# A change to a kernel

A Trainium2 kernel in Tile. Each change is traced through the code before it is run; then its result is given, and at the end why.

## The inputs

From the reference program:

~~~python
D_MODEL = 2048
BATCH = 1
SEQ = 256
DEPTH = 2
N_EVEN = (DEPTH + 1) // 2
N_ODD = DEPTH // 2
SSD_WIDTH = D_MODEL
SSD_HEAD_DIM = 64
SSD_HEADS = SSD_WIDTH // SSD_HEAD_DIM
SSD_GROUPS = 4
SSD_STATE = 128
SSD_CONV = 4
SSD_CHUNK = 256
SSD_CONV_DIM = SSD_WIDTH + 2 * SSD_GROUPS * SSD_STATE
ATT_HEADS = 16
ATT_HEAD_DIM = 128
ATT_WIDTH = ATT_HEADS * ATT_HEAD_DIM
MOBA_BLOCK = 256
MOBA_TOPK = 3
MOBA_Q_CHUNK = 64
ROPE_THETA = 500000.0
ROPE_DIM = ATT_HEAD_DIM // 4
_Z_END = SSD_WIDTH
_XBC_END = _Z_END + SSD_CONV_DIM
_DT_END = _XBC_END + SSD_HEADS
_Q_END = _DT_END + ATT_WIDTH
_K_END = _Q_END + ATT_WIDTH
_V_END = _K_END + ATT_WIDTH
IN0_WIDTH = _V_END + ATT_WIDTH
SPLITS0 = (_Z_END, _XBC_END, _DT_END, _Q_END, _K_END, _V_END)
MIX0_WIDTH = SSD_WIDTH + ATT_WIDTH
S5_WIDTH = D_MODEL
S5_GROUP = 16
S5_GROUPS = S5_WIDTH // S5_GROUP
S5_STATE = 64
S5_SCAN_CHUNK = 128
S5_C_STD = 0.5
DEEPNORM_ALPHA = (2 * DEPTH) ** 0.25
DEEPNORM_BETA = (8 * DEPTH) ** -0.25
~~~

The reference program's inputs, by name, type and shape:

~~~text
x: float32 [1, 256, 2048]
in0_w: float32 [1, 2048, 13344]
conv_w: float32 [1, 4, 3072]
conv_b: float32 [1, 3072]
dt_bias: float32 [1, 32]
a_log: float32 [1, 32]
ssd_d: float32 [1, 32]
ssd_norm_g: float32 [1, 2048]
out0_w: float32 [1, 4096, 2048]
in1_w: float32 [1, 2048, 4096]
s5_lam_re: float32 [1, 128, 64]
s5_lam_im: float32 [1, 128, 64]
s5_log_dt: float32 [1, 128]
s5_b_re: float32 [1, 128, 64, 16]
s5_b_im: float32 [1, 128, 64, 16]
s5_c_re: float32 [1, 128, 16, 64]
s5_c_im: float32 [1, 128, 16, 64]
s5_d: float32 [1, 2048]
glu_w: float32 [1, 2048, 4096]
out1_w: float32 [1, 2048, 2048]
ln_g: float32 [2, 2048]
ln_b: float32 [2, 2048]
~~~

## The kernel

This version passes the check below. Parts that the changes do not touch are left out, as marked.

~~~python
import math
from collections import deque
from contextlib import ExitStack
import numpy as np
import concourse.bass as bass
from concourse import mybir
F32 = mybir.dt.float32
F32R = mybir.dt.float32r
AF = mybir.ActivationFunctionType
OP = mybir.AluOpType
PSUM = bass.MemoryType.PSUM
DRAM = bass.MemoryType.DRAM
P = 128
S = 256
D = 2048
KT = D // P
UK = 2
CU = KT // UK
# ... lines 19 to 25 stand in the diff
NEG = -1e30
SCALE = 128.0 ** -0.5
MAGIC = 12582912.0
PI_C1 = 6.28125
PI_C2 = float(np.float16(2 * math.pi - PI_C1))
PI_C3 = 2 * math.pi - PI_C1 - PI_C2
PI_LIM = 3.1415925
SLOT = np.array([[8 * (q // 4) + 4 * (q % 2) + 2 * ((q // 2 % 2) ^ h) + q // 2 % 2 for q in range(64)] for h in range(2)])
DUP = np.concatenate([SLOT[:, 4 * b : 4 * b + 4].reshape(-1) for b in range(16)])
GORDER = [16 * h + p + 8 * i for h in range(8) for p in range(8) for i in range(2)]
CONST = {}
PARAM = {}
def _fields(table, spec):
    at = 0
    for name, n in spec:
        table[name] = (at, at + n)
        at += n
    return at
NCONST = _fields(CONST, [("ident", 128), ("causal", 256), ("tril", 128), ("smask", 4),
# ... lines 45 to 74 left out
def _blocks(w0, w1, order):
    w0, w1 = (w.reshape(KT // 2, 2, P, 512)[order] for w in (w0, w1))
    pairs = [[w0[:, 0], w1[:, 1]], [w0[:, 1], w1[:, 0]]]
    return np.stack([np.concatenate(p, 2) for p in pairs], 1).reshape(-1, P, UK * 512)
def _layout(inp):
# ... lines 80 to 83 left out
    a["xt"] = np.ascontiguousarray(x.T.reshape(KT, P, S).transpose(1, 0, 2))
    a["xn"] = np.ascontiguousarray(x.reshape(2, P, 4, 512).transpose(2, 1, 0, 3))
    w = f["in0_w"][0]
    z, xs, b, c, dt = w[:, :2048], w[:, 2048:4096], w[:, 4096:4608], w[:, 4608:5120], w[:, 5120:5152]
    q, k, v, g = (w[:, 5152 + 2048 * i : 7200 + 2048 * i] for i in range(4))
    perm = np.concatenate([np.r_[0:16, 32:48, 16:32, 48:128] + 128 * h for h in range(16)])
    q, k = q[:, perm], k[:, perm]
    a["wdt"] = np.ascontiguousarray(dt.reshape(KT, P, 32).transpose(1, 0, 2))
    cols = [_chunk(b)] + [_chunk4(m) for m in (c, xs, z)]
    for h in range(4):
        cols += [(_chunk if i == 2 else _chunk4)(m[:, 512 * h : 512 * h + 512]) for i, m in enumerate((q, k, v, g))]
    a["wi0"] = np.concatenate(cols, 0)
    w = f["out0_w"][0].reshape(32, P, D)
    order = list(range(16, 28)) + list(range(16)) + list(range(28, 32))
    tail = list(range(16, 32)) + list(range(16))
    a["wo0"] = np.concatenate([_chunk(w[tail if c == 3 else order, :, 512 * c : 512 * c + 512].reshape(4096, 512)) for c in range(4)], 0)
    w = f["in1_w"][0]
    a["wi1"] = np.concatenate([_chunk(w[:, :512]), _chunk4(w[:, 512:2048]), _chunk(w[:, 2048:])], 0)
    gw = f["glu_w"][0]
# ... lines 103 to 109 stand in the diff
    pr = np.zeros((P, NPARAM), np.float32)
    def put(name, m):
        lo, hi = PARAM[name]
        pr[: m.shape[0], lo:hi] = m.reshape(m.shape[0], -1)
    ft = list(range(16, 24)) + list(range(16))
    put("convw", f["conv_w"][0].T.reshape(24, P, 4)[ft].transpose(1, 0, 2))
    put("convb", f["conv_b"][0].reshape(24, P)[ft].T)
    put("normg", f["ssd_norm_g"][0].reshape(16, P).T)
    put("ln0g", f["ln_g"][0].reshape(16, P).T)
    put("ln0b", f["ln_b"][0].reshape(16, P).T)
    put("ssdd", np.broadcast_to(f["ssd_d"][0], (P, 32)))
    put("dtb", f["dt_bias"][0][:, None])
    put("alog", f["a_log"][0][:, None])
    def two(m):
        m = np.broadcast_to(m, (128, 64))[GORDER]
        dup = np.concatenate([m[DUP].T, m[DUP].T], 0)
        nat = m.reshape(64, 2, 64).transpose(1, 0, 2).reshape(P, 64)
        pair = m[SLOT].transpose(0, 2, 1).reshape(P, 64)
        return np.concatenate([dup, nat, pair], 1)
# ... lines 129 to 141 left out
def trunk(tc, io, out):
    nc = tc.nc
    V, A, G, T = nc.vector, nc.scalar, nc.gpsimd, nc.tensor
# ... lines 145 to 148 left out
    with ExitStack() as top:
        enter = top.enter_context
        cst = enter(tc.tile_pool(name="cst", bufs=1))
        slot = enter(tc.tile_pool(name="slot", bufs=1))
        st = enter(tc.tile_pool(name="st", bufs=4))
        main = enter(tc.tile_pool(name="main", bufs=1, space=PSUM))
        dram = enter(tc.tile_pool(name="dram", bufs=1, space=DRAM))
        ct = cst.tile([P, NCONST], F32, name="consts")
        pt = cst.tile([P, NPARAM], F32, name="params")
        def C(name):
            lo, hi = CONST[name]
            return ct[:, lo:hi]
        def PR(name):
            lo, hi = PARAM[name]
            return pt[:, lo:hi]
        ident = C("ident")
        def aux():
            return auxp.tile([P, 512], F32, tag="aux", name=nm("aux"))
        def big(tag, shape, dt=F32):
            return slot.tile(shape, dt, tag=tag, name=nm(tag))
        units = []
        for name in ("wi0", "wo0", "wi1", "wglu", "wo1"):
            units += [io[name][i] for i in range(io[name].shape[0])]
        ready = {}
        special = {}
        nsplit = [0]
        early = {}
# ... lines 176 to 181 stand in the diff
            pin = ExitStack()
            if engine in line:
                pin.enter_context(tc.issue_after(line[engine].ins))
            return pin
        def chained(engine, f, *args, **kw):
            with inline(engine):
                ins = f(*args, **kw)
            line[engine] = ins
            return ins
        def split_high(n, raw, wh):
            with inline(A):
                ins = A.activation(wh, raw, AF.Copy)
            if A in line:
                line[A] = ins
            return ins
        def split(n, raw, wh, wl, high=None):
            high = high or split_high(n, raw, wh)
            with inline(V):
                low = V.tensor_tensor(wl, raw, wh.bitcast(F32), op=OP.subtract)
# ... lines 201 to 213 left out
                raw = st.tile([P, UK, 512], F32, tag="raw", name=nm("raw"))
# ... lines 215 to 241 left out
        def run(job):
            with ExitStack() as pin:
                for ins in splits.get(min(unit[0] + 2, nsplit[0] - 1), ()):
                    pin.enter_context(tc.issue_after(ins.ins))
                job()
        def pump(left):
            n = -(-len(jobs) // max(left, 1))
            for _ in range(n):
                run(jobs.popleft())
            if back:
                goal[1] += len(back) / max(goal[0] - unit[0], 1)
            while back and goal[1] >= 1.0:
                run(back.popleft())
                goal[1] -= 1.0
        def drain():
            while jobs:
                run(jobs.popleft())
        def finish():
            while back:
                run(back.popleft())
            goal[1] = 0.0
        def banks():
            turnno[0] += 1
            return [main.tile([P, 512], F32, tag=f"m{turnno[0] % 2}{o}", name=nm("main")) for o in range(2)]
        def xmm(ps, o, wpair, j, hk, start, stop, cs=slice(0, 2 * S), acc=None):
            (xh, xl), k = hk
# ... lines 268 to 275 stand in the diff
            if 0 in terms:
                T.matmul(ps[o].rearrange("p (a n) -> p a n", a=2), wh[:, j, sl], x2[:, :, k, :], start=start, stop=False,
                         skip_group_check=True)
            if 1 in terms:
                T.matmul(ps[o][:, 0:S], wl[:, j, sl], x2[:, 0, k, :], start=False, stop=stop, skip_group_check=True)
        def quads(t):
            return t.rearrange("p k (j n) -> p (k j) n", n=S)
        def product_pairs(hl, wide=None):
            ps = wide or banks()
            nu = CU if wide else CU // 2
            for u in range(nu):
                split_to(unit[0] + 3)
                wpair = ready.pop(unit[0])
                if not wide:
                    wpair = [quads(t) for t in wpair]
                nj, last = 2 if wide else 4, u == nu - 1
                steps = [(j, o) for j in range(nj) for o in range(len(ps))]
                if last:
                    steps = [(j, o) for o in range(len(ps)) for j in range(nj)]
                with inline(T):
                    for part in ([steps[:nj], steps[nj:]] if last else [steps]):
                        for terms, (j, o) in [(t, s) for t in ((0,), (1,)) for s in part]:
                            pairmm(ps, wpair, j, o, hl(u * nj + j), u == 0 and j == 0, last and j == nj - 1, terms)
# ... lines 299 to 304 left out
        def wmm(ps, u, nu, hl, wpair, late=None):
# ... lines 306 to 310 left out
            for terms in ((0, 2), (1,)) if late else ((0, 1, 2),):
                if late and terms == (1,):
                    late()
                for j, o in steps:
                    first, end = u == 0 and j == 0, u == nu - 1 and j == UK - 1
                    (xh, xl), k = hl(u * UK + j)
                    sl = slice(o * P, o * P + P)
                    for i in terms:
                        l, r = ((wh, xh), (wh, xl), (wl, xh))[i]
                        T.matmul(pv[o // 2][:, o % 2, :], l[:, j, sl], r[:, k, :],
                                 start=first and i == 0 and o % 2 == 0, stop=end and i == 2 and o % 2 == 1,
                                 skip_group_check=True)
        def product(kind, hl, nu=CU, prelude=None, late=None):
            ps = banks()
            for u in range(nu):
# ... lines 326 to 331 left out
                else:
                    last = u == nu - 1
                    steps = [(j, o) for o in range(2) for j in range(UK)] if last else [(j, o) for j in range(UK) for o in range(2)]
                    for j, o in steps:
                        xmm(ps, o, wpair, j, hl(u * UK + j), u == 0 and j == 0, last and j == UK - 1)
# ... lines 337 to 339 left out
        def product_pair(hl, between, after):
            pss = [banks(), banks()]
            for lo, hi in ((0, CU - 2), (CU - 2, CU)):
                for n, ps in enumerate(pss):
                    for u in range(lo, hi):
                        split_to(unit[0] + 3)
                        wpair = ready.pop(unit[0])
                        for j in range(UK):
                            for o in range(2):
                                xmm(ps, o, wpair, j, hl(u * UK + j), u == 0 and j == 0, u == CU - 1 and j == UK - 1)
                        unit[0] += 1
                        pump(hi - 1 - u)
                    if hi == CU:
# ... lines 353 to 355 left out
        def product_apart(hl, nu, nk, after, mid=None, spare=None):
# ... lines 357 to 367 left out
            for o in range(2):
                parted = 2 if spare and o == 1 else 0
                for i in range(nk - parted):
                    split_to(min(base + i + 3, base + nk + 3))
                    u = nu - nk + i
                    with ExitStack() as pin:
                        if mid and o == 1 and i == nk - 2:
                            pin.enter_context(tc.issue_after(mid().ins))
# ... lines 376 to 378 left out
                if parted:
# ... lines 380 to 382 left out
                    for cs, acc in ((slice(0, S), None), (slice(S, 2 * S), part)):
                        for u, j in steps:
                            xmm(ps, o, ready[base + u - nu + nk], j, hl(u * UK + j), acc is not None and (u, j) == steps[0],
                                (u, j) == steps[-1], cs, acc)
# ... lines 387 to 393 left out
        def transpose4(dst, srcs):
            for i, s in enumerate(srcs):
                end = T.transpose(dst[:, i * P : i * P + P], s, ident)
            return end
# ... lines 398 to 401 left out
        def warm(n, z=idle):
            px, m = aux(), min(z.shape[1], P)
            for i in range(n):
                T.matmul(px[:m, 0 : z.shape[1]], z[:, 0:m], z, start=i == 0, stop=i == n - 1)
# ... lines 406 to 415 left out
        auxp = ax.enter_context(tc.tile_pool(name="auxp", bufs=4, space=PSUM))
        with ExitStack() as l0:
            wk = l0.enter_context(tc.tile_pool(name="wk", bufs=1))
            pp = l0.enter_context(tc.tile_pool(name="pp", bufs=1))
            def a4(shape, dt=F32):
                return wk.tile(shape, dt, tag="a4", bufs=6, name=nm("a4"))
            def b3(shape):
                return wk.tile(shape, F32, tag="b3", bufs=4, name=nm("b3"))
            def c2(shape):
                return wk.tile(shape, F32, tag="c2", bufs=3, name=nm("c2"))
# ... lines 426 to 436 left out
            for i in range(1, CU):
# ... lines 438 to 451 left out
            def dt_mm():
                wdt = a4([P, KT, 32])
                nc.sync.dma_start(wdt, io["wdt"])
                wdp = wk.tile([P, KT, 64], F32R, tag="a4", bufs=6, name="wdp")
# ... lines 456 to 458 left out
                for k in range(KT):
                    T.matmul(pdt, wdp[:, k, :], xh[:, k, :], start=k == 0, stop=False, skip_group_check=True)
                    T.matmul(pdt[:32], wdp[:, k, 0:32], xl[:, k, :], start=False, stop=k == KT - 1, skip_group_check=True)
# ... lines 462 to 465 left out
            def dt_jobs():
# ... lines 467 to 503 left out
                def turn():
                    sx, na, e, r = h["d"]
                    u, w2, pl, dtv = h["e"]
                    px = aux()
                    for t in range(2):
                        T.transpose(px[:, t * 32 : t * 32 + 32], dtv[:, t * P : t * P + P], ident[:32, :32])
                        T.transpose(px[:, 64 + t * 32 : 96 + t * 32], r[:, t * P : t * P + P], ident[:32, :32])
                    A.activation(dts.rearrange("p t h -> p (t h)"), px[:, 0:64], AF.Copy)
                    A.activation(cums.rearrange("p t h -> p (t h)"), px[:, 64:128], AF.Copy)
# ... lines 513 to 515 left out
            def conv_jobs(ps, ft, f0, acc):
                def tap(f, p):
                    def go():
                        src = c2([P, S])
                        joined(src, p)
                        A.activation(acc[:, f, :], src, AF.Identity, bias=cb[:, ft + f : ft + f + 1], scale=cw[:, ft + f, 3:4])
                        for k in (2, 1, 0):
                            sh = 3 - k
                            V.scalar_tensor_tensor(acc[:, f, sh:], src[:, : S - sh], cw[:, ft + f, k : k + 1], acc[:, f, sh:],
                                                   op0=OP.mult, op1=OP.add)
                    return go
                jobs.extend([tap(f0 + o, p) for o, p in enumerate(ps)])
            def silu_job(dst, acc):
                jobs.append(lambda: A.activation(dst, acc, AF.Silu))
            bT = a4([P, 4, S])
            cT = a4([P, 4, S])
            acc = a4([P, 4, S])
            conv_jobs(product_pairs(xpair, [aux() for _ in range(4)]), 0, 0, acc)
            silu_job(bT, acc)
            jobs.append(dt_mm)
            with tc.issue_after(lastraw[0].ins):
                nc.sync.dma_start(ct, io["consts"])
            dts_todo = deque(dt_jobs())
            acc = a4([P, 4, S])
            for i in range(2):
                conv_jobs(product_pairs(xpair), 4, 2 * i, acc)
                if i == 0:
                    jobs.append(dts_todo.popleft())
            silu_job(cT, acc)
            fmem = cf0[:, 1, :]
            cbm = fmem[:, 0:1536].rearrange("p (g n) -> p g n", g=4)
            def cb_job(gs):
                def go():
                    pxs = [aux() for g in gs]
                    for px, g in zip(pxs, gs):
                        T.matmul(px[:, 0:256], bT[:, g, 0:P], cT[:, g, :], start=True, stop=True)
                        T.matmul(px[:, 256:384], bT[:, g, P:S], cT[:, g, P:S], start=True, stop=True)
                    for px, g in zip(pxs, gs):
                        V.tensor_tensor(cbm[:, g, 0:128], px[:, 0:128], C("tril"), op=OP.mult)
                        A.activation(cbm[:, g, 128:256], px[:, 128:256], AF.Copy)
                        V.tensor_tensor(cbm[:, g, 256:384], px[:, 256:384], C("tril"), op=OP.mult)
# ... lines 557 to 596 left out
            def table_jobs():
# ... lines 598 to 602 left out
                def parts():
# ... lines 604 to 649 left out
                return [parts, norms, parts2, weights, power(1, 0, 0), power(2, 1, 0), signed] + [qpower(i) for i in (3, 2, 1, 0)]
            turns = []
            def phasor_job(b):
                def go():
                    with tc.issue_after(turns[-1].ins):
                        phasors(b)
                return go
            def phasors(b):
                sl = slice(4 * b, 4 * b + 4)
                cs, p0, p1 = (c2([P, 2, 4, 64]) for _ in range(3))
                G.memset(cs[:, 0, :, 0:1], 1.0)
                G.memset(cs[:, 1, :, 0:1], 0.0)
                for i in range(2):
                    G.tensor_copy(cs[:, i, :, 1], phi[:, i, sl])
                n = 1
                while n < 64:
                    m = min(n, 63 - n)
                    for i, p in enumerate((p0, p1)):
                        G.tensor_tensor(p[:, :, :, 0:m], cs[:, :, :, 1 : m + 1],
                                        cs[:, i, :, n : n + 1].unsqueeze(1).to_broadcast([P, 2, 4, m]), op=OP.mult)
                    G.tensor_tensor(cs[:, 0, :, n + 1 : n + 1 + m], p0[:, 0, :, 0:m], p1[:, 1, :, 0:m], op=OP.subtract)
                    G.tensor_tensor(cs[:, 1, :, n + 1 : n + 1 + m], p0[:, 1, :, 0:m], p1[:, 0, :, 0:m], op=OP.add)
                    n *= 2
                nc.gpsimd.dma_start(wb[b][:, 1280:1792].rearrange("p (a n) -> p a n", a=2), cs.rearrange("p a q c -> p a (q c)"))
            pend = []
            def block_jobs(b):
                h = {}
                gs = slice(8 * b, 8 * b + 8)
                def bars():
                    with tc.issue_after(lastraw[0].ins):
                        loads()
                    wides()
                def loads():
                    bc = h["bc"] = pp.tile([P, 4, 8, 16], F32, tag="bc", name=nm("bc"))
                    nc.sync.dma_start(bc.rearrange("p a g m -> p (a g m)"), io["s5bc"][b].rearrange("p a g m -> p (a g m)"))
                    bt = h["bt"] = pp.tile([P, 2, 4, 64], F32, tag="bt", bufs=2, name=nm("bt"))
                    nc.sync.dma_start(bt.rearrange("p r a n -> p (r a n)"), io["s5bt"][b])
                    lt = h["lt"] = pp.tile([P, 4, 2, 64], F32, tag="lt", bufs=2, name=nm("lt"))
# ... lines 688 to 691 left out
                def wides():
                    bc = h["bc"]
                    bb = h["bb"] = pp.tile([P, 8, 16, 4], F32, tag="bb", bufs=2, name=nm("bb"))
# ... lines 695 to 700 left out
                def fcs():
                    bc = h["bc"]
                    ft = h["ft"] = pp.tile([P, 8, 16, 4], F32, tag="ft", bufs=2, name=nm("ft"))
# ... lines 704 to 710 left out
                def ets():
# ... lines 712 to 714 left out
                    for r, dst in enumerate((et, te)):
# ... lines 716 to 723 left out
                def pes():
                    pk = hk["pk"] = aux()
                    for n, d in enumerate((pend.pop(), h)):
# ... lines 727 to 751 left out
            with tc.issue_after(lastraw[0].ins):
# ... lines 753 to 757 left out
            goal[0] = unit[0] + 4 * CU
            xs = cf0[:, 0, :].rearrange("p (t n) -> p t n", t=2)
            held = deque()
            def xs_jobs(j):
                xT, acc = a4([P, 4, S]), a4([P, 4, S])
                for i in range(2):
                    conv_jobs(product_pairs(xpair), 8 + 4 * j, 2 * i, acc)
                silu_job(xT, acc)
# ... lines 766 to 781 left out
            def head_jobs(k):
# ... lines 783 to 807 left out
                def apply():
                    y = d["y"] = aux()
                    for at, n in ((0, 256), (256, 128)):
                        for p in range(2):
                            for i in range(2):
                                h = 2 * (k - 1 + p) + i
                                yo = y[64 * i : 64 * i + 64, p * S + (256 - n) : p * S + S]
                                T.matmul(yo, xs[:, at // 256, 64 * h : 64 * h + 64], d[p][:, i, at : at + n],
                                         start=at == 0 and p == 0, stop=at > 0 and p == 1, skip_group_check=True)
# ... lines 817 to 833 left out
            def rms_job():
                px = aux()[:, 0:S]
                T.matmul(px, ones, ssq, start=True, stop=True)
                V.tensor_scalar(ssq, px, 1.0 / D, EPS, op0=OP.mult, op1=OP.add)
# ... lines 838 to 850 left out
            for j in range(4):
# ... lines 852 to 854 left out
                if j == 0:
                    jobs.extend(held)
                    goal[0] = unit[0] + 6 * CU
# ... lines 858 to 875 left out
            def attn_jobs(g, qT, kT, v, sg):
                for hp in range(2):
                    hold = {}
                    def score(i, hp=hp, hold=hold):
                        def go():
                            h = 2 * hp + i
                            if i == 0:
                                hold["sn"] = b3([P, 2, 384])
                                hold["mx"] = wk.tile([P, 4], F32, tag="mx", bufs=2, name=nm("mx"))
                                hold["sm"] = wk.tile([P, 4], F32, tag="sm", bufs=2, name=nm("sm"))
                            sn, mx, sm = hold["sn"], hold["mx"], hold["sm"]
                            px = aux()
                            T.matmul(px[:, 0:128], qT[:, h, 0:P], kT[:, h, 0:P], start=True, stop=True)
                            T.matmul(px[:, 128:384], qT[:, h, P:S], kT[:, h, :], start=True, stop=True)
                            m0, m1 = mx[:, 2 * i : 2 * i + 1], mx[:, 2 * i + 1 : 2 * i + 2]
                            V.tensor_tensor_reduce(out=sn[:, i, 0:128], in0=px[:, 0:128], in1=C("causal")[:, 128:256], scale=-SCALE,
                                                   scalar=-NEG, op0=OP.add, op1=OP.min, accum_out=m0)
                            V.tensor_tensor_reduce(out=sn[:, i, 128:384], in0=px[:, 128:384], in1=C("causal"), scale=-SCALE,
# ... lines 894 to 912 left out
                    def pv(hp=hp, hold=hold):
                        pT = hold["pT"]
                        px = aux()
                        for i in range(2):
                            h = 2 * hp + i
                            hs = slice(h * P, h * P + P)
                            po = px[:, i * S : i * S + S]
# ... lines 920 to 927 left out
                        V.tensor_tensor(sv, px.rearrange("p (i n) -> p i n", i=2), sv, op=OP.mult)
# ... lines 929 to 931 left out
            for g in range(4):
# ... lines 933 to 939 left out
                if g == 0:
# ... lines 941 to 945 left out
                    goal[0] = unit[0] + 13 * CU + 6 * CU
# ... lines 947 to 977 left out
            ps = product("x", mixhl, 2 * CU, prelude=lambda u: drain() if u == 4 else None)
            x1[0] = big("D", [P, 2, D])
            jobs.append(lambda ps=ps: res0(a4([P, 2, 512]), ps, 0, (0, 1)))
            for j in range(1, 3):
                ps = product("x", mixhl, 2 * CU)
# ... lines 983 to 993 left out
        with ExitStack() as lt:
            tp = lt.enter_context(tc.tile_pool(name="tp", bufs=1))
            keep[0], keep[1] = tp, range(unit[0] + 2 * CU - NKEEP, unit[0] + 2 * CU)
# ... lines 997 to 1003 left out
            def turn(t, f0):
# ... lines 1005 to 1007 left out
                px = tail[t, f0] = aux()
                with inline(T):
                    end = line[T] = transpose4(px, [x1n[:, t, f * P : f * P + P] for f in range(f0, f0 + 4)])
                return end
            def shifted(t, f0, engine=A):
                px = tail[t, f0]
                vt = tail[t, f0] = tp.tile([P, 4, P], F32, tag="vt", bufs=2, name=nm("vt"))
                for i in range(4):
                    f = f0 + i
                    g, b = PR("ln0g")[:, f : f + 1], PR("ln0b")[:, f : f + 1]
                    if engine is V:
                        chained(V, V.tensor_scalar, vt[:, i, :], px[:, i * P : i * P + P], g, b, op0=OP.mult, op1=OP.add)
                    else:
                        chained(A, A.activation, vt[:, i, :], px[:, i * P : i * P + P], AF.Identity, bias=b, scale=g)
            def parted(t, f0):
                pv = tail[t, f0].rearrange("p f (c s) -> p f s c", s=4)
                hv, lv = (x1t[n][:, f0 : f0 + 4, P * t : P * t + P].rearrange("p f (s c) -> p f s c", s=4) for n in "hl")
                chained(A, A.activation, hv, pv, AF.Copy)
                return lambda: chained(V, V.tensor_tensor, lv, pv, hv.bitcast(F32), op=OP.subtract)
            def sums(ps, t):
# ... lines 1028 to 1041 left out
            def after0(ps, t):
                lastps[t] = ps
                if t == 0:
                    sums(ps, 0)
                    norm(0)
            def mid():
                for f in (0, 4, 8, 12):
                    end = turn(0, f)
                return end
            product_apart(tailhl, 2 * CU, NKEEP, after0, mid)
# ... lines 1052 to 1056 left out
            sums(lastps[1], 1)
# ... lines 1058 to 1070 left out
            def x1part(ps, t, us):
                xh, xl = x1t["h"], x1t["l"]
                sl = slice(t * P, t * P + P)
                for u in us:
                    wh, wl = ready[base + u]
                    with inline(T):
                        for j in range(UK):
                            k = u * UK + j
                            for i, (l, r) in enumerate(((xh, wh), (xh, wl), (xl, wh))):
                                end = T.matmul(ps[t], l[:, k, sl], r[:, j, :], start=k == 0 and i == 0, stop=k == KT - 1 and i == 2)
                    line[T] = end
# ... lines 1082 to 1099 left out
            for u in range(CU):
                x1part(first1, 1, (u,))
                split_to(min(base + CU + u, base + CU + 3))
            unit[0] = base + CU
# ... lines 1104 to 1106 left out
        with ExitStack() as l1:
            wk = l1.enter_context(tc.tile_pool(name="wk1", bufs=2))
            scan = l1.enter_context(ExitStack())
            scanps = l1.enter_context(ExitStack())
            ws = scan.enter_context(tc.tile_pool(name="ws", bufs=2))
            sp = scanps.enter_context(tc.tile_pool(name="sp", bufs=1, space=PSUM))
            turnps = [lambda j: sp.tile([P, 2, 512], F32, tag=("enc", "dec")[j % 2], name=nm("turn"))[:, 0, :]]
            def w1(tag, shape, bufs=2, dt=F32):
                pool = ws if tag in ("ut", "um", "wt", "rt", "ys") else wk
                return pool.tile(shape, dt, tag=tag, bufs=bufs, name=nm(tag))
# ... lines 1117 to 1121 left out
            def u_first(ps):
                def go():
                    px = sp.tile([P, 2, 512], F32, tag="enc", name=nm("turn"))
                    uts = [w1("ut", [P, 2, S]) for i in range(2)]
                    for t in range(2):
                        row = w1(("p1", "p2")[t], [P, 2, 256]).rearrange("p a n -> p (a n)")
                        A.activation(row, ps[t], AF.Copy)
                        transpose4(px[:, t, :], [row[:, f * P : f * P + P] for f in range(4)])
                        pv = px[:, t, :].rearrange("p (f s c) -> p f s c", f=4, s=4)
# ... lines 1131 to 1159 left out
            def ssm(b):
# ... lines 1161 to 1173 left out
                def enc():
                    px = d["x"] = sp.tile([P, 2, 512], F32, tag="enc", name=nm("enc"))
                    wt, u = d["w"], um[b // 2]
                    for q in range(2):
                        for r in range(2):
                            for e, i, at in tiles:
                                a = 2 * q + e
                                T.matmul(px[64 * at : 64 * at + 64, i, r * 128 + q * 64 : r * 128 + q * 64 + 64],
                                         wt[64 * i : 64 * i + 64, a * P + 64 * r : a * P + 64 * r + 64],
                                         u[64 * i : 64 * i + 64, 4 * b2 + a, :], start=True, stop=True)
                def turned(src):
                    p1, p2 = w1("p1", [P, 2, 256]), w1("p2", [P, 2, 256])
                    for p, t in ((p1, d["cos"]), (p2, d["sin"])):
                        if src is None:
# ... lines 1188 to 1206 left out
                def dec():
                    wt, u, gt = d["w"], um[b // 2], d["g"]
                    py = d["y"] = sp.tile([P, 2, 512], F32, tag="dec", name=nm("dec"))
                    for q in range(2):
                        for part in range(3):
                            for e, i, at in tiles:
                                a = 2 * q + e
                                rows = slice(64 * at, 64 * at + 64)
                                o = py[64 * e : 64 * e + 64, at, q * 64 : q * 64 + 64]
                                if part == 0:
                                    rhs = u[rows, 8 + 2 * b2 + q, :] if e else u[rows, 4 * b2 + a, :]
                                    T.matmul(o, wt[rows, 1024 + 64 * a : 1088 + 64 * a], rhs, start=True, stop=False)
                                else:
                                    k = 512 + 256 * (part - 1) + 64 * (2 * i + q)
                                    n = 64 * (2 * i + q)
                                    T.matmul(o[:, 1:64], wt[rows, k : k + 64], gt[rows, part - 1, n : n + 63], start=False, stop=part == 2)
# ... lines 1223 to 1262 left out
            sg1 = wk.tile([P, 2, D], F32, tag="sg1", bufs=1, name="sg1")
            for j in range(8):
                if j == 0:
                    jobs.append(u_first(first1))
                elif j < 4:
                    def half(ps, i, j=j):
                        ut = w1("ut", [P, 2, S])
                        u_sum(ps, ut)
                        u_store(ut, j, i)
                    for i in range(2):
                        ps = product_pairs(x1pair)
                        jobs.append(lambda ps=ps, i=i, f=half: f(ps, i))
                else:
                    ps = product("x", x1hl)
                    jobs.append(lambda ps=ps, j=j: [A.activation(sg1[:, t, 512 * j - 2048 : 512 * j - 1536], ps[t], AF.Silu) for t in range(2)])
                if j == 0:
                    back.extend([lambda fs=fs: [f() for f in fs] for t, fs in sorted(steps.items())])
                    goal[0] = unit[0] + 7*CU+10
            def y5hl(k):
                return (y5["h"], y5["l"]), k
            y2 = big("CF", [P, 2, KT, S], F32R)
# ... lines 1284 to 1290 stand in the diff
                V.tensor_tensor(lo, pv, ho.bitcast(F32), op=OP.subtract)
            rest = lambda: None
            def residual(j, row):
                sl = slice(512 * j, 512 * j + 512)
                def part(r, op):
                    t = row()
                    nc.gpsimd.dma_start(t, lnrow(r)[:, sl])
                    xv = x1[:, :, sl]
                    return lambda: V.tensor_tensor(xv, xv, t.unsqueeze(1).to_broadcast([P, 2, 512]), op=op)
                return [part(0, OP.mult), part(1, OP.add)]
            def row1():
                return w1("p2", [P, 2, 256]).rearrange("p a n -> p (a n)")
            def glu_jobs(ps, j):
                d = {}
                def gate():
                    sb = w1("gt", [P, 2, 256])
                    t1 = d["t"] = w1("p1", [P, 2, 256])
                    for t in range(2):
                        A.activation(sb[:, t, :], ps[t][:, 256:512], AF.Sigmoid)
                    for t in range(2):
                        V.tensor_tensor(t1[:, t, :], ps[t][:, 0:256], sb[:, t, :], op=OP.mult)
                    V.tensor_tensor(t1, t1, sg1[:, :, 256 * j : 256 * j + 256], op=OP.mult)
                jobs.extend([gate, rest, rest, lambda: turned_in(2 * j, [d["t"][:, o, :] for o in range(2)])])
            def y2hl(k):
                return (y2h, y2l), k
            def scanned():
                finish()
                jobs.extend(residual(0, row1))
            product_pair(y5hl, scanned, glu_jobs)
            scan.close()
            scanps.close()
            gp = l1.enter_context(tc.tile_pool(name="gp", bufs=1, space=PSUM))
            turnps[0] = lambda j: gp.tile([P, 512], F32, tag="turn", name=nm("turn"))
            set0 = 1 - turnno[0] % 2
            NF = len(FAST)
            forms = l1.enter_context(tc.tile_pool(name="fa", bufs=1)).tile([P, 2, NF, 2, 2, P], F32R, name="forms")
            fx = l1.enter_context(tc.tile_pool(name="fx", bufs=1))
            def form_jobs():
                n = NF * 2 * S
                h = {}
                def whole():
                    h["x"] = fx.tile([P, NF, 2, 2, P], F32, tag="mix", bufs=2, name="fsum")
                    xv, hv, lv = (m.rearrange("p i f t n -> p (i f t n)") if m is h["x"] else
                                  m[:, 2 * FAST[0] : 2 * FAST[0] + 2 * NF, :].rearrange("p k n -> p (k n)") for m in (h["x"], y5["h"], y5["l"]))
                    V.tensor_tensor(xv, hv.bitcast(F32), lv.bitcast(F32), op=OP.add)
                def sums():
                    x = h["x"]
                    a11, a12, a21, a22 = x[:, :, 0, 0], x[:, :, 1, 0], x[:, :, 0, 1], x[:, :, 1, 1]
                    V.tensor_tensor(a22, a21, a22, op=OP.add)
                    V.tensor_tensor(a21, a11, a21, op=OP.subtract)
                    V.tensor_tensor(a11, a22, a11, op=OP.subtract)
                    V.tensor_tensor(a12, a12, a11, op=OP.subtract)
                def parts():
                    xv, hv, lv = (m.rearrange("p i f t n -> p (i f t n)") for m in (h["x"], forms[:, 0], forms[:, 1]))
                    A.activation(hv, xv, AF.Copy)
                    V.tensor_tensor(lv, xv, hv.bitcast(F32), op=OP.subtract)
                return [whole, sums, parts]
            def fast_unit(raws, fast, second):
                def go(n):
                    raw = st.tile([P, UK, 512], F32, tag="raw", name=nm("raw"))
                    lastraw[0] = nc.sync.dma_start(raw.rearrange("p k n -> p (k n)"), units[n])
                    wh, wl = (st.tile([P, UK, 512], F32R, tag=t, name=nm(t)) for t in ("wh", "wl"))
                    if not (fast and second):
                        raws[0] = raw
                        split(n, raw, wh, wl)
                        return
                    ra = raws[0]
                    ta, tb = (fx.tile([P, 2, 512], F32, tag="mix", bufs=2, name=nm("mix")) for _ in range(2))
                    V.tensor_tensor(ta, ra, raw[:, 1:2, :].to_broadcast([P, 2, 512]), op=OP.subtract)
                    V.tensor_tensor(tb[:, 0, :], ta[:, 1, :], ra[:, 0, :], op=OP.add)
                    V.tensor_tensor(tb[:, 1, :], raw[:, 0, :], tb[:, 0, :], op=OP.subtract)
                    got = [(wh, wl)]
                    A.activation(wh[:, 0, :], raw[:, 0, :], AF.Copy)
                    V.tensor_tensor(wl[:, 0, :], raw[:, 0, :], wh[:, 0, :].bitcast(F32), op=OP.subtract)
                    for t, pool, bufs in ((ta, fx, 2), (tb, st, 4)):
                        th, tl = (pool.tile([P, UK, 512], F32R, tag=tag, bufs=bufs, name=nm(tag)) for tag in ("wh", "wl"))
                        high = A.activation(th, t, AF.Copy)
                        low = V.tensor_tensor(tl, t, th.bitcast(F32), op=OP.subtract)
                        got.append((th, tl))
                    splits[n] = (high, low)
                    ready[n] = got
                    nsplit[0] += 1
                return go
# ... lines 1374 to 1380 stand in the diff
                    if start:
# ... lines 1382 to 1388 stand in the diff
                    return [m[:, j, :] for m in w]
                t = {}
                def tile(tag):
                    return w1(tag, [P, 2, 256]).rearrange("p a n -> p (a n)")
                def middle():
                    t["1"], t["3"] = tile("p1"), tile("gt")
                    A.activation(t["1"], ps["1"], AF.Copy)
                    t["2"] = tile("p1")
                def middle1():
                    V.tensor_tensor(t["2"], ps["6"], t["1"], op=OP.add)
                    V.tensor_tensor(t["3"], t["2"], ps["5"], op=OP.subtract)
                def middle2():
                    t["4"] = tile("gt")
                    V.tensor_tensor(t["2"], t["2"], ps["7"], op=OP.add)
                    V.tensor_tensor(t["4"], t["2"], ps["5"], op=OP.subtract)
                    if "x0" in t:
                        V.tensor_tensor(t["4"], t["4"], t["x0"], op=OP.add)
                def end():
                    V.tensor_tensor(t["4"], ps["x"], t["4"], op=OP.add)
                    A.activation(t["4"], t["4"], AF.Sigmoid)
                    V.tensor_tensor(t["3"], ps["3"], t["3"], op=OP.add)
                    A.activation(t["3"], t["3"], AF.Sigmoid)
                    V.tensor_tensor(t["1"], ps["2"], t["1"], op=OP.add)
                    V.tensor_tensor(t["2"], ps["4"], t["2"], op=OP.add)
                def gate(o):
                    def go():
                        y, s = t["12"[o]], t["34"[o]]
                        V.tensor_tensor(s, s, sg1[:, o, 512 * g : 512 * g + 512], op=OP.mult)
                        V.tensor_tensor(y, y, s, op=OP.mult)
# ... lines 1418 to 1424 stand in the diff
                    if fast:
                        n = FAST.index(pair)
                        s = {(k, o): [forms[:, m, n, k, o, :] for m in range(2)] for k in range(2) for o in range(2)}
                        b, ta, tb = b
                        parts = [("1", x[0, 0], sub(a, 0)), ("3", s[1, 0], sub(a, 1)), ("2", x[1, 0], sub(b, 0)),
                                 ("5", s[1, 1], sub(ta, 0)), ("7", s[0, 1], sub(ta, 1)),
                                 ("6", s[0, 0], sub(tb, 0)), ("4", x[1, 1], sub(tb, 1))]
# ... lines 1432 to 1438 stand in the diff
                    unit[0] += 2
                    if i == f0 - 1:
                        t["x0"] = fx.tile([P, 512], F32, tag="x0", name=nm("x0"))
                        A.activation(t["x0"], ps.pop("x"), AF.Copy)
                    if i == f1:
                        middle()
                        run(middle1)
                        run(middle2)
                    if extra:
                        run(extra.popleft())
                    pump(CU - 1 - i)
                end()
# ... lines 1451 to 1465 stand in the diff
            jobs.extend(residual(1, row1))
            first2 = product("x", y2hl)
        with ExitStack() as l2:
            tp = l2.enter_context(tc.tile_pool(name="tp2", bufs=1))
            tpp = l2.enter_context(tc.tile_pool(name="tpp", bufs=1, space=PSUM))
            keep[0], keep[1] = tp, range(unit[0] + 2 * CU, unit[0] + 3 * CU)
            gb1 = big("AB", [P, 2, D])
            nc.gpsimd.dma_start(gb1[:, 0, :], lnrow(2))
            nc.gpsimd.dma_start(gb1[:, 1, :], lnrow(3))
            def res1(ps, j, t):
                dst = x1[:, t, 512 * j : 512 * j + 512]
                V.scalar_tensor_tensor(dst, dst, ALPHA, ps[t], op0=OP.mult, op1=OP.add)
                V.bn_stats(st1[:, t, j, :], dst)
            for j in range(3):
                if j == 1:
                    for i in (2, 3):
                        jobs.extend(residual(i, lambda: tp.tile([P, 512], F32, tag="row", bufs=2, name=nm("row"))))
                ps = product("x", y2hl, prelude=lambda u: split_to(unit[0] + 3 + u) if j == 2 else None) if j else first2
                for t in range(2):
                    jobs.append(lambda ps=ps, j=j, t=t: res1(ps, j, t))
            def whole(t):
# ... lines 1487 to 1491 left out
                def piece(i):
                    def go():
                        sl = slice(576 * i, min(576 * i + 576, D))
                        xv = x1[:, t, sl]
                        if i == 3:
                            A.activation(xv, xv, AF.Identity, bias=mr[:, 3:4], scale=mr[:, 2:3])
                            G.tensor_tensor(xv, xv, gb1[:, 0, sl], op=OP.mult)
                            G.tensor_tensor(xv, xv, gb1[:, 1, sl], op=OP.add)
                        else:
                            V.scalar_tensor_tensor(xv, xv, mr[:, 0:1], gb1[:, 0, sl], op0=OP.subtract, op1=OP.mult)
                            V.scalar_tensor_tensor(xv, xv, mr[:, 2:3], gb1[:, 1, sl], op0=OP.mult, op1=OP.add)
                        (nc.sync if i % 2 else nc.scalar).dma_start(out[t * P : t * P + P, sl], xv)
                    return go
                return [first] + [piece(i) for i in (3, 0, 1, 2)]
            NB = 360
# ... lines 1507 to 1509 left out
            def scaled_row(i):
                def go():
                    sl = slice(NB * i, NB * i + NB)
                    A.activation(gn[:, i, :], gb1[:, 0, sl], AF.Copy, scale=-1.0)
                    V.tensor_tensor(xg[:, i, :], x1[:, 1, sl], gb1[:, 0, sl], op=OP.mult)
                return go
            def last():
# ... lines 1517 to 1519 left out
                def then(f, *args, **kw):
                    with ExitStack() as pin:
                        if chain:
                            pin.enter_context(tc.issue_after(chain[-1].ins))
# ... lines 1524 to 1536 left out
                with tc.issue_after(first.ins):
                    root = A.activation(mr[:, 3:4], mr[:, 2:3], AF.Sqrt)
                with tc.issue_after(root.ins):
# ... lines 1540 to 1558 left out
                for i in range(2):
                    sl = slice(NB * i, NB * i + NB)
                    A.activation(x1[:, t, sl], pf[i], AF.Copy, scale=mr[:, 2:3])
                    nc.scalar.dma_start(out[t * P : t * P + P, sl], x1[:, t, sl])
            ps_t = {}
            def after1(ps, t):
                ps_t[t] = ps
                if t == 0:
                    jobs.extend(whole(0) + [scaled_row(0), scaled_row(1)])
                else:
                    jobs.append(last)
            product_apart(y2hl, CU, CU, after1, spare=lambda: tpp.tile([P, 512], F32, name="part"))
# ... lines 1571 to 1585 left out
~~~

## The check

Each version is built for the chip and then run in the instruction-level simulator with its race detector on. The run must end, and the outputs must be finite and agree with the reference within bounds. A version can fail by a data race, a semaphore race, a deadlock, NaN or inf, wrong values, a read of memory that it has not written, or a refusal by the build. The simulator fills memory that was never written with NaN and refuses most reads of bytes that still belong to an earlier tile. Tile gives a tile its slot at its first write; tiles of one tag take their slots in the order in which the code first writes them, while other ready work may be reordered; a deadlock over slots is found when the kernel is built.

## Change 1, to the kernel above

~~~diff
--- before.py
+++ after.py
@@ -19,7 +19,7 @@
 ALPHA = 4.0 ** 0.25
 NKEEP = 6
 FAST = [2, 3]
-STEPS = {1: [0, 1, 2, 3, 4, 5, 6, 7], 2: [2, 3, 0, 1, 4, 5, 6, 7], 3: [2, 3, 0, 1, 4, 5, 6, 7]}
+STEPS = [0, 1, 4, 2, 3, 5, 6, 7]
 WARM0 = 10
 FIRST = 3
 EPS = 1e-5
@@ -103,7 +103,7 @@
     w = np.stack([gw[:, :512].reshape(D, 2, 256), gw[:, 2048:2560].reshape(D, 2, 256)], 2)
     first = [0, 1, 2, 3, 4, 5, 8, 9, 10, 11, 12, 13, 6, 7, 14, 15]
     w = _chunk(w.reshape(D, 1024))
-    blocks = [_blocks(gw[:, 512 * g : 512 * g + 512], gw[:, 2048 + 512 * g : 2560 + 512 * g], STEPS[g]) for g in (1, 2, 3)]
+    blocks = [_blocks(gw[:, 512 * g : 512 * g + 512], gw[:, 2048 + 512 * g : 2560 + 512 * g], STEPS) for g in (1, 2, 3)]
     a["wglu"] = np.concatenate([w[first]] + blocks, 0)
     a["wo1"] = _chunk(f["out1_w"][0])
     a["lnr"] = np.stack([f["ln_g"][0], f["ln_b"][0], f["ln_g"][1], f["ln_b"][1]])
@@ -176,6 +176,7 @@
         splits = {}
         keep = [None, range(0)]
         lastraw = [None]
+        lastmm = [None]
         room = {}
         line = {}
         def inline(engine):
@@ -268,8 +269,9 @@
             wh, wl = wpair
             sl = slice(o * P, o * P + P)
             for i, (l, r) in enumerate(((xh, wh), (xh, wl), (xl, wh))):
-                T.matmul((ps[o] if acc is None else acc)[:, cs], l[:, k, sl], r[:, j, cs], start=start and i == 0, stop=stop and i == 2,
+                end = T.matmul((ps[o] if acc is None else acc)[:, cs], l[:, k, sl], r[:, j, cs], start=start and i == 0, stop=stop and i == 2,
                          skip_group_check=True)
+            lastmm[0] = end
         def pairmm(ps, wpair, j, o, hk, start, stop, terms=(0, 1)):
             (x2, k), (wh, wl) = hk, wpair
             sl = slice(o * P, o * P + P)
@@ -1284,7 +1286,8 @@
             y2h, y2l = y2[:, 0], y2[:, 1]
             def turned_in(f0, rows):
                 px = turnps[0](f0 // 2)
-                transpose4(px, [rows[o][:, f * P : f * P + P] for f in range(2) for o in range(2)])
+                with tc.issue_after(lastmm[0].ins):
+                    transpose4(px, [rows[o][:, f * P : f * P + P] for f in range(2) for o in range(2)])
                 pv = px.rearrange("p (f s c) -> p f s c", f=4, s=4)
                 ho, lo = (y[:, f0 : f0 + 2, :].rearrange("p f (t c s) -> p (f t) s c", t=2, s=4) for y in (y2h, y2l))
                 A.activation(ho, pv, AF.Copy)
@@ -1374,7 +1377,7 @@
             tags = {"1": f"m{set0}0", "x": f"m{set0}0", "5": f"m{set0}1", "6": f"m{1 - set0}0", "7": f"m{1 - set0}1", "2": "g0", "3": "g1", "4": "g2"}
             def glu_group(g, extra=()):
                 ps, extra = {}, deque(extra)
-                kinds = [k in FAST for k in STEPS[g]]
+                kinds = [k in FAST for k in STEPS]
                 f0, f1 = kinds.index(True), kinds.index(True) + NF - 1
                 def mm(name, x, w, last):
                     start = name not in ps
@@ -1382,7 +1385,7 @@
                         ps[name] = (main if tags[name][0] == "m" else gp).tile([P, 512], F32, tag=tags[name], name=nm("main" if tags[name][0] == "m" else "more"))
                     (xh, xl), (wh, wl) = x, w
                     for i, (l, r) in enumerate(((xh, wh), (xh, wl), (xl, wh))):
-                        T.matmul(ps[name], l, r, start=start and i == 0, stop=last and i == 2, skip_group_check=True)
+                        lastmm[0] = T.matmul(ps[name], l, r, start=start and i == 0, stop=last and i == 2, skip_group_check=True)
                 def act(k, t):
                     return [y5[n][:, k, t * P : t * P + P] for n in "hl"]
                 def sub(w, j):
@@ -1418,7 +1421,7 @@
                     return go
                 def half(i):
                     return lambda: turned_in(4 * g + 2 * i, [t["12"[o]][:, 256 * i : 256 * i + 256] for o in range(2)])
-                for i, (pair, fast) in enumerate(zip(STEPS[g], kinds)):
+                for i, (pair, fast) in enumerate(zip(STEPS, kinds)):
                     split_to(unit[0] + 3)
                     a, b = ready.pop(unit[0]), ready.pop(unit[0] + 1)
                     x = {(k, o): act(2 * pair + k, o) for k in range(2) for o in range(2)}
@@ -1432,7 +1435,7 @@
                         for name, xv, w in parts[1:] + parts[:1] if i == f0 > 0 else parts:
                             mm(name, xv, w, i == f1 and name in "1567")
                     else:
-                        for name in "x324" if i == CU - 1 or i < f0 else "234x":
+                        for name in "234x" if i > f1 and i < CU - 1 else "x324":
                             o, n = int(name in "4x"), int(name in "3x")
                             for k in range(2):
                                 mm(name, x[k, o], sub(a, k) if k == n else sub(b, n), k == 1 and (i == CU - 1 or name == "x" and i == f0 - 1))
@@ -1451,15 +1454,13 @@
                 jobs.extend([gate(0), gate(1), half(0), rest, half(1)])
             base = unit[0]
             for g in (1, 2, 3):
-                for i, pair in enumerate(STEPS[g]):
+                for i, pair in enumerate(STEPS):
                     raws = [None]
                     for k in range(2):
                         if pair in FAST:
                             special[base + 16 * g - 16 + 2 * i + k] = fast_unit(raws, True, k)
             whole, sums, parts = form_jobs()
-            run(whole)
-            run(sums)
-            glu_group(1, [parts])
+            glu_group(1, [whole, sums, parts])
             for g in (2, 3):
                 glu_group(g)
             turnno[0] += 1
~~~

### Trace

1. The diff, hunk by hunk.
 - `STEPS`: a dict per group becomes one list `[0, 1, 4, 2, 3, 5, 6, 7]`.
 - `_blocks(..., STEPS)`: the host order of `wglu` for g = 1, 2, 3.
 - `lastmm = [None]`: a new cell.
 - `xmm`: stores its third matmul in `lastmm`.
 - `turned_in`: the four transposes issue after `lastmm[0]` on TensorE.
 - `kinds`, the `mm` store into `lastmm`, and the `enumerate(zip(STEPS, kinds))` loop.
 - Name order `"234x" if i > f1 and i < CU - 1 else "x324"`: PSUM tags m00..m11, g0..g2.
 - `special` indices from the list.
 - `whole`, `sums`, `parts` become three `extra` jobs of `glu_group(1)`: pool `fx` tag `mix` (2 slots), `forms`, `y5`.

2. Weight order. The host packs `w.reshape(KT // 2, 2, P, 512)[order]`, so position i holds pair STEPS[i]. The kernel uses `x = act(2 * pair + k, o)` with the same list. Position 2 is pair 4, rows 8 and 9, on both sides. `_blocks` swaps halves by k, which `sub(a, k) if k == n else sub(b, n)` undoes as before. Closed.

3. Accumulation flags. kinds = F F F T T F F F, so f0 = 3 and f1 = 4.
 - i = 0: order x, 3, 2, 4; each name is absent from `ps`, so k = 0 starts each bank.
 - i = 2: "x" stops at k = 1 (`i == f0 - 1`), is copied to `t["x0"]` and popped.
 - i = 3: `parts[1:] + parts[:1]` puts "1" last; it shares tag m{set0}0 with "x", freed by the x0 copy.
 - i = 4: 1, 5, 6, 7 stop, and `middle` copies "1" out.
 - i = 5: "234x" opens a second "x" in that bank after the copy.
 - i = 7: "x324" with k == 1 stops x, 3, 2, 4.
 `middle2` adds `x0` and `end` adds the second x, so the two parts of the sum meet. Each tag is its own bank, so no `first_mm` clears another group's bits (the Trainium skill, PSUM page). Closed.

4. Can the `lastmm` pin loop? The transposes wait on TensorE for an already traced matmul. In `product_pair` the first `turned_in` comes after `xmm` ran, so `lastmm[0]` is set. For g = 2, the last traced matmul needs a bank freed by the reads in group 1's `end()`, and those do not need the transposes of `half`. The edge points backwards only. Closed.

5. Data order of `forms`. At i = 0 the loop runs `whole`, at i = 1 `sums`, at i = 2 `parts` (`if extra: run(extra.popleft())`). The first read of `forms` is at i = 3. The writes precede it in the code, and `y5` was complete for `product_pair`. Values close.

6. Slots of `mix`. Who holds the two?
 `whole` writes `h["x"]` (NF·2·2·128 = 1024 floats) under tag `mix`, bufs=2. Its last readers are in `parts`: `A.activation(hv, xv, AF.Copy)` and the VectorE subtract. The second unit of a fast pair writes `ta` and `tb`, also tag `mix`, bufs=2. With x alive, ta takes the other slot and tb needs x's slot, released only after `parts`.

7. When are ta and tb traced? Fast units: `special[base + 16 * g - 16 + 2 * i + k]` with i = 3, 4 gives base+6..base+9 for g = 1. The second unit of the first pair is base+7. The trips:
 - i = 0: `split_to(base+3)`, then whole.
 - i = 1: `split_to(base+5)`, then sums.
 - i = 2: `split_to(base+7)`, then the products, `unit[0] += 2` to base+6, then parts.
 Is base+7 included by `split_to(base+7)`? Its body is left out. Printed uses speak for an inclusive bound: after `unit[0] += 1`, `run` pins on `splits.get(min(unit[0] + 2, nsplit[0] - 1))`, and that unit[0] + 2 is the very argument old unit + 3. The x1part loop calls `split_to(min(base + CU + u, base + CU + 3))` from u = 0 and then sets `unit[0] = base + CU`, one new unit per trip only if inclusive. The four slots of `st` also match units n..n+3.

8. So at i = 2 the code traces ta and tb of base+7 before `parts`. By itself that is not a cycle: `parts` depends only on `sums`, and ready work may be reordered ahead of the write of tb. Does anything tie `parts` behind tb?
 `run` does: `for ins in splits.get(min(unit[0] + 2, nsplit[0] - 1), ()): pin.enter_context(tc.issue_after(ins.ins))`. Here unit[0] + 2 = base+8 and nsplit - 1 = base+7, so it takes `splits[base+7]`. `fast_unit` sets `splits[n] = (high, low)` after its loop over (ta, tb), so these are tb's: `high = A.activation(th, t, AF.Copy)` on ScalarE and `low` on VectorE, both reading tb.
 The activation of `parts` is therefore pinned behind tb's high on ScalarE, and its subtract behind tb's low on VectorE.

9. The cycle, closed by hand: tb's first write waits for x's slot; x's release waits for the two instructions of `parts`; these wait by issue order for high and low of tb; those wait for tb's first write. ta holds the other slot, and its own readers include `V.tensor_tensor(tb[:, 0, :], ta[:, 1, :], ...)`, so it cannot free either.
 The earlier version for comparison: `parts` ran at i = 0 with unit[0] = base+2, nsplit - 1 = base+3, an ordinary unit, and the first ta/tb was base+5 at i = 1. The pin did not reach tb. Here three jobs were put inside the loop while the fast pair moved by only one position.

10. Groups 2 and 3: no x in `mix`. Fast units lie at relative 6..9, so each set of ta, tb follows splits of the set before, whose slots depend on no pinned job. Space: no new tile. Operands are unchanged in engine and memory. Nothing further.

11. Weighing. Weights, flags, forms order and the `lastmm` edges all close. The `mix` slot cycle holds on every schedule once `split_to` includes its bound, which the printed uses indicate although the body is left out. With an exclusive bound base+7 would come at i = 3, after `parts`, and nothing would fail. The forecast is a slot deadlock found at build.

Verdict before the run: it deadlocks (chance of passing: 21 in 100).

### Result

The version deadlocked.

~~~text
DeadlockException: Deadlock detected!
Tile AB_2091_12607 (needed by I-12608, InstDMACopy from kernel.py::1474) is waiting for a slot of tag 'AB' of pool 'slot' (bufs=1); all of that tag's slots are held by AB_1603_9930.
Tile raw_1877_11557 (needed by I-11558, InstDMACopy from kernel.py::231) is waiting for a slot of tag 'raw' of pool 'st' (bufs=4); all of that tag's slots are held by raw_1847_11447, raw_1850_11453, raw_1860_11500, raw_1863_11506.
Tile mix_1854_11458 (needed by I-11460, InstTensorTensor from kernel.py::1363) is waiting for a slot of tag 'mix' of pool 'fx' (bufs=2); all of that tag's slots are held by fsum_11398, mix_1853_11457.
If the tiles on a line above must be live at the same time, raise bufs= for their tag or give some of them another tag.
  line 1583, in kernel: with _tile.TileContext(nc, schedule_with_timeline_sim=True) as tc:
~~~

## Trying a fix

Step 9 found it: `fsum_11398` is `whole`'s x, `mix_1853_11457` is ta, and `mix_1854_11458` is the waiting tb; the `raw` and `AB` lines queue behind it. A repair must keep `parts` off `splits[base+7]`; running each extra before `split_to` does so without a third slot.

~~~diff
--- before.py
+++ after.py
@@ -1423,4 +1423,6 @@
                     return lambda: turned_in(4 * g + 2 * i, [t["12"[o]][:, 256 * i : 256 * i + 256] for o in range(2)])
                 for i, (pair, fast) in enumerate(zip(STEPS, kinds)):
+                    if extra:
+                        run(extra.popleft())
                     split_to(unit[0] + 3)
                     a, b = ready.pop(unit[0]), ready.pop(unit[0] + 1)
@@ -1448,6 +1450,4 @@
                         run(middle1)
                         run(middle2)
-                    if extra:
-                        run(extra.popleft())
                     pump(CU - 1 - i)
                 end()
~~~

At i = 2 `parts` now comes before `split_to(base+7)`, with unit[0] = base+4 and the newest split base+5, an ordinary unit. Its pin cannot reach tb, so x's slot is freed. `forms` is still written before i = 3, and no tile is added. The remaining risk is a second cycle that the first hid: `middle` of group 2 waits for `p1` while `half(1)` waits on `lastmm`. That edge appears to point backwards. Chance of passing: 77 in 100.

The patched version passed the check.

The run confirms that moving the extras ends the deadlock; the patched version was not run on a chip. The patch cures the fault, and the `base+5` pin rests on the left-out `split_to`. "A repair must keep `parts` off `splits[base+7]`" is too strong: a slot for `fsum` outside the two of `mix` also breaks the cycle. Given up: `whole` again precedes group 1's first `split_to`.

## Why change 1 failed

A job that releases a slot may not be pinned behind an instruction that cannot run before that slot is free. The rule follows from the code: `issue_after` makes `parts` wait for the readers of `tb`, while the tag holds only two tiles. The message shows the slot wait; the pin back is read from `run` and `fast_unit`. Before the change `parts` ran at i = 0, likely pinned to an ordinary unit.

On a chip. The build stops while the instructions are being ordered, so no program exists and nothing reaches a chip.

The trace in hindsight. The forecast was right, by the real cause. Steps 6 to 9 decided it, and their numbers hold on a recount with NF = 2. In step 7, "one new unit per trip" holds at most for u = 0 to 3, because `min` caps the bound at base + CU + 3. In step 9 only `whole` and `sums` are new to the loop: `parts` was already its one extra, and it moved from i = 0 to i = 2.

Step 7 rested on the left-out body of `split_to`, read as inclusive from its printed uses; step 8's values depend on it. The first result supports that reading, since an exclusive bound would have put base+7 after `parts`. Step 4's answer on the `lastmm` pins is borne out too: the patched version keeps them and passes.

To carry over. When jobs are moved later in a loop whose `run` pins them behind recent splits, check whether the split they are pinned to needs a slot of a tag that the job itself must release.
